# A change to a kernel

A Trainium2 kernel in raw Bass for eight cores. Each change is traced through the code before it is run; then its result is given, and at the end why.

## The inputs

From the reference program:

~~~python
D_MODEL = 1024
BATCH = 1
SEQ = 512
DEPTH = 1
GRID_W = 64
CTX_LEN = 256
N_HEADS = 8
QK_NOPE_DIM = 128
ROPE_DIM = 64
V_HEAD_DIM = 128
QK_HEAD_DIM = QK_NOPE_DIM + ROPE_DIM
Q_LORA_RANK = 256
KV_LORA_RANK = 128
ROPE_BASE = 10000.0
ATTN_SCALE = QK_HEAD_DIM ** -0.5
Q_BLOCK = 128
POOL_WINDOWS = (2, 4, 8, 16)
POOL_GROUPS = 4
POOL_WIDTH = D_MODEL
POOL_GROUP_DIM = POOL_WIDTH // POOL_GROUPS
N_BRANCHES = 2
KV_IN = KV_LORA_RANK + ROPE_DIM
Q_OFF = KV_IN
POOL_OFF = Q_OFF + Q_LORA_RANK
GATE_OFF = POOL_OFF + POOL_WIDTH
IN_WIDTH = GATE_OFF + N_BRANCHES * D_MODEL
PEER_HEADS = 8
N_KEYS = 128
N_EXPERTS = N_KEYS * N_KEYS
PEER_QDIM = 256
PEER_HALF = PEER_QDIM // 2
PEER_TOPK = 16
TOKEN_CHUNK = 128
EPS = 1e-6
kernel_name = "hybrid_mla_pool_peer_dit_block"
_drawn_inputs = setup_inputs
def setup_inputs(seed: int = 0) -> dict:
    key = jax.random.key(seed)
    ks = jax.random.split(key, 22)
    f32 = jnp.float32
    def nrm(k, shape, scale):
        return jax.random.normal(k, shape, f32) * scale
    def gain(k, shape):
        return 1.0 + 0.1 * jax.random.normal(k, shape, f32)
    return {
        "x": nrm(ks[0], (BATCH, SEQ, D_MODEL), 1.0),
        "c": nrm(ks[1], (BATCH, D_MODEL), 1.0),
        "ctx": nrm(ks[2], (BATCH, CTX_LEN, D_MODEL), 1.0),
        "c_ctx": nrm(ks[3], (D_MODEL,), 1.0),
        "w_ada": nrm(ks[4], (DEPTH, D_MODEL, 6 * D_MODEL), 0.5 * D_MODEL ** -0.5),
        "b_ada": nrm(ks[5], (DEPTH, 6 * D_MODEL), 0.01),
        "g_mix_pre": gain(ks[6], (DEPTH, D_MODEL)),
        "g_mix_post": gain(ks[7], (DEPTH, D_MODEL)),
        "g_ffn_pre": gain(ks[8], (DEPTH, D_MODEL)),
        "g_ffn_post": gain(ks[9], (DEPTH, D_MODEL)),
        "w_in": nrm(ks[10], (DEPTH, D_MODEL, IN_WIDTH), D_MODEL ** -0.5),
        "g_q_lora": gain(ks[11], (DEPTH, Q_LORA_RANK)),
        "w_uq": nrm(ks[12], (DEPTH, Q_LORA_RANK, N_HEADS * QK_HEAD_DIM), Q_LORA_RANK ** -0.5),
        "g_kv_lora": gain(ks[13], (DEPTH, KV_LORA_RANK)),
        "w_ukv": nrm(ks[14], (DEPTH, KV_LORA_RANK, N_HEADS * (QK_NOPE_DIM + V_HEAD_DIM)), KV_LORA_RANK ** -0.5),
        "w_pool": nrm(ks[15], (DEPTH, POOL_GROUPS, POOL_GROUP_DIM, POOL_GROUP_DIM), POOL_GROUP_DIM ** -0.5),
        "pool_scale": gain(ks[16], (DEPTH, POOL_WIDTH)),
        "w_out": nrm(ks[17], (DEPTH, D_MODEL, D_MODEL), D_MODEL ** -0.5),
        "peer_wq": nrm(ks[18], (DEPTH, D_MODEL, PEER_HEADS * PEER_QDIM), D_MODEL ** -0.5),
        "peer_keys": nrm(ks[19], (DEPTH, 2, N_KEYS, PEER_HALF), PEER_HALF ** -0.5),
        "peer_u": nrm(ks[20], (DEPTH, N_EXPERTS, D_MODEL), D_MODEL ** -0.5),
        "peer_v": nrm(ks[21], (DEPTH, N_EXPERTS, D_MODEL), D_MODEL ** -0.5),
    }
def setup_inputs(seed=0):
    import zlib
    import numpy as np
    out = dict(_drawn_inputs(seed))
    spreads = {}
    factors = {'g_q_lora': 3.154}
    for name, (base, spread) in spreads.items():
        noise = np.random.default_rng([zlib.crc32(name.encode()), seed]).standard_normal(out[name].shape)
        drawn = base * np.exp(spread * noise) if base else spread * noise
        out[name] = __import__('jax').numpy.asarray(drawn.astype(out[name].dtype))
    for name, factor in factors.items():
        out[name] = (out[name] * factor).astype(out[name].dtype)
    return out
~~~

## The kernel

This version passes the check below. Parts that the changes do not touch are left out, as marked.

~~~python
import concourse.bass as bass
from concourse import mybir
from contextlib import ExitStack
F32 = mybir.dt.float32
U32 = mybir.dt.uint32
ALU = mybir.AluOpType
ACT = mybir.ActivationFunctionType
AX = mybir.AxisListType
CORES = 8
P = 128
D = 1024
KC = D // P
# ... lines 13 to 17 left out
OWN = T // CORES
PAD = 8
SPAN = OWN + 2 * PAD
MINE = slice(PAD, PAD + OWN)
H = 8
# ... lines 23 to 26 left out
SCALE = float(QDIM) ** -0.5
WINDOWS = (2, 4, 8, 16)
PH = 8
HG = PH // 2
NK = 128
TOPK = 16
SLOTS = HG * TOPK
EPS = 1e-6
CHUNK = 2 * D
# ... lines 36 to 50 left out
for _k, _w in TABLES.items():
    TAB_AT[_k] = _n
    _n += _w
NTAB = _n
SAME = {"iota": TOPK, "inv_count": len(WINDOWS) * OWN, "inside": SPAN}
SAME_AT = {}
_n = 0
for _k, _w in SAME.items():
    SAME_AT[_k] = _n
    _n += _w
NSAME = _n
# ... lines 62 to 68 stand in the diff
        name, _, n = item.partition("*")
        for _ in range(int(n or 1)):
            stream.append((name, seen.get(name, 0), "dve" if name == "ada_rows" else "pe"))
            seen[name] = seen.get(name, 0) + 1
    return stream
STREAM = _stream()
AT = {(n, i): at for at, (n, i, _) in enumerate(STREAM)}
# ... lines 76 to 86 stand in the diff
class Steps:
    def __init__(self, eng, sem):
        self.eng, self.sem, self.n = eng, sem, 0
    def add(self, ins):
        ins.then_inc(self.sem, 1)
        self.n = self.n + 1
    def sync(self):
        self.eng.wait_ge(self.sem, self.n)
    def link(self, ins):
        self.add(ins)
        self.sync()
def build(nc, a, out):
    ctx = ExitStack()
    with ctx:
        arena_bytes = nc.sbuf_bytes_remaining // 64 * 64
        ctx.enter_context(nc.sbuf_tensor("arena", [P, arena_bytes // 4], F32))
# ... lines 103 to 115 left out
        sb = Region(0)
# ... lines 117 to 145 left out
        o_rs = sb("o_rs", [P, 1])
# ... lines 147 to 151 left out
        idx = sb("idx", [P, SLOTS], U32)
        dot = sb("dot", [P, SLOTS])
        gel = sb("gel", [P, SLOTS])
        gate = sb("gate", [P, HG, TOPK])
        gsum = sb("gsum", [P, HG])
        grec = sb("grec", [P, HG])
# ... lines 158 to 192 left out
        RING_AT = sb.at
        sb = Region(p_t_start)
# ... lines 195 to 198 left out
        sb = Region(silu_bc_start)
# ... lines 200 to 206 left out
        sb = Region(START)
# ... lines 208 to 211 left out
        sb = Region(kv_start)
# ... lines 213 to 217 left out
        sb = Region(EARLY)
# ... lines 219 to 222 left out
        sb = Region(EARLY)
# ... lines 224 to 228 left out
        q_t = [sb(f"q_t{b}", [P, 2, P]) for b in range(2)]
        s_sb = [sb(f"s_sb{b}", [P, 2, NK]) for b in range(HG)]
        s_work = sb("s_work", [P, 2, NK])
        cand = sb("cand", [P, TOPK, TOPK])
        cand_work = sb("cand_work", [P, TOPK * TOPK])
        cand8 = sb("cand8", [P, 8, 8])
        top = sb("top", [P, 2, TOPK])
        top_i = sb("top_i", [P, 2, TOPK], U32)
        best = sb("best", [P, TOPK])
        pos = sb("pos", [P, TOPK], U32)
        pos_half = sb("pos_half", [P, 2, TOPK], U32)
# ... lines 240 to 252 stand in the diff
        RING = (arena_bytes - RING_AT) // (4 * CHUNK)
        ring = [sb(f"ring{b}", [P, CHUNK]) for b in range(RING)]
        ps = ctx.enter_context(nc.psum_tensor("ps", [P, 8, 512], F32))
        def bank(n, w=512):
            return ps[:, n, 0:w]
        def banks2(n, w):
            return ps[:, n:n + 2, :].rearrange("p a b -> p (a b)")[:, 0:w]
        def tiles(n, w=OWN):
            return ps[:, n, 0:KC * w].rearrange("p (k t) -> p k t", t=w)
        def col(name, n=0):
            return cols[:, COL_AT[name] + n:COL_AT[name] + n + 1]
# ... lines 264 to 269 left out
        def chunk(name, i, parts):
            w = a[name].shape[2]
            return ring[AT[name, i] % RING][:, 0:w].rearrange("p (a b) -> p a b", a=parts)
        def sem(name):
            return ctx.enter_context(nc.semaphore(name))
# ... lines 275 to 279 left out
        ring_in = [sem(f"ring_in{b}") for b in range(RING)]
        rows_in = [sem(f"rows_in{b}") for b in range(RING)]
        pe_used, dve_used, v_used = sem("pe_used"), sem("dve_used"), sem("v_used")
        dve_step, act_step, pool_step = sem("dve_step"), sem("act_step"), sem("pool_step")
# ... lines 284 to 308 left out
            sem, ("gates_ready", "gp_ready", "mrg_tok_ready", "mrg_turned", "mrg_ready"))
        y_tok_ready, y_turned = sem("y_tok_ready"), sem("y_turned")
        y_sq_ready, y_sum_done, y_std_ready, x_mid_ready = map(
            sem, ("y_sq_ready", "y_sum_done", "y_std_ready", "x_mid_ready"))
        xm_part_ready = sem("xm_part_ready")
        xm_sq_ready, xm_sum_done, xm_std_ready = map(sem, ("xm_sq_ready", "xm_sum_done", "xm_std_ready"))
        hf_ready, hf_turned, hf_tok_ready = sem("hf_ready"), sem("hf_turned"), sem("hf_tok_ready")
        q_tok_ready, q_turned = sem("q_tok_ready"), sem("q_turned")
        late_in, silu_gate_ready, gate_rows_done = map(sem, ("late_in", "silu_gate_ready", "gate_rows_done"))
        gate_in = [sem(f"gate_in{n}") for n in range(len(ENDS))]
        gcol_ready, gdiag_ready, final_rows_done, final_rows_ready = map(
# ... lines 320 to 328 stand in the diff
            sem, ("o_sq_ready", "o_sum_done", "o_std_ready", "out_ready", "out_stored"))
        NCH = len(STREAM)
        def wait_free(eng, at):
            before = at - RING
            if before < 0:
                return
            if before >= NCH:
                eng.wait_ge(v_used, before - NCH + 1)
            else:
                eng.wait_ge(pe_used if STREAM[before][2] == "pe" else dve_used, _use_count(before))
        def wait_chunk(eng, name, i):
            at = AT[name, i]
            eng.wait_ge(ring_in[at % RING], 16 * (at // RING + 1))
        def wait_used(eng, name, i):
            eng.wait_ge(pe_used, _use_count(AT[name, i]))
        block = ctx.enter_context(nc.Block())
        @block.sync
        def _(sp):
            for at, (name, i, _) in enumerate(STREAM):
                if at == 1:
                    sp.dma_start(w_kv[:, :, :], a["w_kv"]).then_inc(kv_w_in, 16)
                if at in X_BEFORE:
                    b = X_BEFORE.index(at)
                    sp.dma_start(x_t[:, 2 * b:2 * b + 2, :].rearrange("p k t -> p (k t)"), a["x_t"][b]).then_inc(x_in[b], 16)
# ... lines 353 to 360 stand in the diff
        def _(pool):
            step = Steps(pool, pool_step)
            g = nc.gpsimd
            g.memset(ones[:, :], 1.0).then_inc(ones_ready, 1)
            pool.wait_ge(ones_ready, 1)
            g.affine_select(ident[:, :], ones[:, :], pattern=[[-1, P]], compare_op=ALU.is_equal, fill=0.0, base=0,
                            channel_multiplier=1).then_inc(ident_ready, 1)
            g.memset(silu[:, :, :], 0.0).then_inc(silu_cleared, 1)
            for i in range(4):
                pool.wait_ge(x_in[i], 16)
            step.link(g.tensor_copy(x_own[:, :, :], x_t[:, :, MINE]))
# ... lines 372 to 376 left out
            step.link(g.tensor_tensor(h_in[:, :, :], h_own[:, :, :], inside, ALU.mult))
            step.link(g.tensor_tensor(win[0][:, :, 1:SPAN], h_in[:, :, 0:SPAN - 1], h_in[:, :, 1:SPAN], ALU.add))
            lo, hi, sh, cur = 1, SPAN, 1, 0
            for n in range(len(WINDOWS)):
                step.link(g.tensor_tensor(h_pool[:, n, :, :], win[cur][:, :, MINE],
                                          inv[:, n, :].unsqueeze(1).to_broadcast([P, KC, OWN]), ALU.mult))
                g.tensor_tensor(h_pool[:, n, :, :], h_pool[:, n, :, :], h_in[:, :, MINE],
                                ALU.subtract).then_inc(h_pool_ready, 1)
                if n < len(WINDOWS) - 1:
                    nl, nh = lo + sh, hi - sh
                    step.link(g.tensor_tensor(win[1 - cur][:, :, nl:nh], win[cur][:, :, nl - sh:nh - sh],
                                              win[cur][:, :, nl + sh:nh + sh], ALU.add))
                    lo, hi, sh, cur = nl, nh, 2 * sh, 1 - cur
            pool.wait_ge(gates_ready, 2)
            pool.wait_ge(rows_copied, 2)
            g.tensor_tensor(gates[:, 1, :], gates[:, 1, :], scale_row[:, :], ALU.mult).then_inc(gp_ready, 1)
            for s in range(SLOTS):
                at = NCH + s
                if s == SLOTS // 2:
                    pool.wait_ge(gcol_ready, 2)
                    g.tensor_copy(silu_gate[:, :, :], silu[:, :, 0:1].to_broadcast([P, KC, OWN])).then_inc(silu_gate_ready, 1)
                    g.tensor_tensor(gcol_diag[:, :, :], ident[:, :].unsqueeze(1).to_broadcast([P, KC, P]),
                                    gcol_ffn[:, :].unsqueeze(2).to_broadcast([P, KC, P]), ALU.mult).then_inc(gdiag_ready, 1)
# ... lines 400 to 433 stand in the diff
            f = nc.scalar.activation
            act.dma_start(small[:, :], a["small"]).then_inc(small_in, 16)
            act.dma_start(same_rows[0:2, :], a["rows"]).then_inc(rows_loaded, 16)
            act.wait_ge(ones_ready, 1)
            f(spare[:, 0:1], ones[:, 0:1], ACT.Silu)
            act.wait_ge(small_turned, 1)
            act.wait_ge(silu_cleared, 1)
            f(silu[:, :, 0:2], bank(6, SMALL_N).rearrange("p (k s) -> p k s", s=2), ACT.Silu).then_inc(silu_ready, 1)
            f(cols[:, :], ps[:, 6, SMALL_N:SMALL_N + NCOLS], ACT.Copy).then_inc(cols_ready, 1)
            f(spare[:, 1:2], ones[:, 0:1], ACT.Sqrt)
# ... lines 444 to 477 left out
            for at in (0, QUARTER):
                f(shift_kv[at:at + 1, 0:LAT], ps[at:at + 1, 2, 2 * KV_W:2 * KV_W + LAT], ACT.Copy).then_inc(shift_kv_ready, 1)
                f(shift_kv[at:at + 1, LAT:], ps[at:at + 1, 3, 2 * KV_W:2 * KV_W + ROPE], ACT.Copy).then_inc(shift_kv_ready, 1)
# ... lines 481 to 549 left out
            act.dma_start(late_rows[0:2, :], a["late_rows"]).then_inc(late_in, 16)
            for s in range(SLOTS):
# ... lines 552 to 555 left out
                if s == SLOTS - 8:
                    act.wait_ge(final_rows_done, 1)
                    f(x_mid_tok[:, :], bank(4), ACT.Copy).then_inc(final_rows_ready, 1)
                    f(gcol_row[:, :], bank(5), ACT.Copy).then_inc(final_rows_ready, 1)
            f(spare[:, 2:3], col("eps"), ACT.Sqrt)
            for side, done, n in ((0, acc_left, 1), (1, v_used, SLOTS)):
                act.wait_ge(done, n)
                w = slice(side * D // 4, (side + 1) * D // 4)
                f(y_sq.rearrange("p k t -> p (k t)")[:, w], bank(2 + side, D // 4), ACT.Square,
                  accum_out=o_ss[:, side:side + 1]).then_inc(o_sq_ready, 1)
# ... lines 566 to 568 left out
        def _(dve):
# ... lines 570 to 591 left out
            def mod_rows(i):
                if i == 0:
                    dve.wait_ge(silu_row_ready, 1)
                wait_chunk(dve, "ada_rows", i)
                rows = chunk("ada_rows", i, 2)
                for n in range(2):
                    m = BLOCKS[2 * i + n]
                    ins = v.scalar_tensor_tensor(out=rows[:, n, :], in0=rows[:, n, :], scalar=1.0, in1=silu_row[:, :],
                                                 op0=ALU.mult, op1=ALU.mult, accum_out=modf_raw[:, m:m + 1])
                    if n == 0:
                        step.add(ins)
                    else:
                        ins.then_inc(dve_used, 1)
            dve.wait_ge(cols_ready, 1)
            for k in range(KC):
                dve.wait_ge(mod_done, k + 1)
                both = bada[:, 0:2 * KC].rearrange("p (w k) -> p w k", w=2)[:, :, k:k + 1].to_broadcast([P, 2, 2])
                v.tensor_tensor(modc[:, k, :, :], ps[:, 7, 0:4].rearrange("p (w s) -> p w s", w=2),
                                both, ALU.add).then_inc(mod_copied, 1)
                dve.wait_ge(mod_copied, k + 1)
                v.tensor_scalar(a_mix[:, k, :], modc[:, k, 1, :], 1.0, col("g_mix_pre", k),
                                ALU.add, ALU.mult).then_inc(a_mix_ready, 1)
                dve.wait_ge(a_mix_ready, k + 1)
                dve.wait_ge(kv_w_in, 16)
                for s in range(2):
                    v.tensor_scalar(w_kva[:, k, s, :], w_kv[:, k, :], a_mix[:, k, s:s + 1], None,
                                    ALU.mult).then_inc(w_kva_ready, 1)
# ... lines 619 to 623 left out
                if k == KC - 2:
                    dve.wait_ge(x_std_ready, 1)
                    step.link(v.reciprocal(own_rs[:, :], x_std[:, 0:SPAN]))
                    v.tensor_tensor(h_own[:, :, :], x_t[:, :, 0:SPAN], own_rs[:, :].unsqueeze(1).to_broadcast([P, KC, SPAN]),
                                    ALU.mult).then_inc(xn_ready, 1)
# ... lines 629 to 631 left out
            v.reciprocal(x_rs[:, :], ps[:, 1, C:C + KT]).then_inc(x_rs_ready, 1)
            step.link(v.tensor_scalar(gq_scaled[:, :], colv("g_q"), SCALE, None, ALU.mult))
            mod_rows(3)
            def mod_vector(n):
                dve.wait_ge(dve_used, 4 * n + 4)
                step.sync()
                at = slice(n * KC, (n + 1) * KC)
                step.link(v.tensor_tensor(modf[:, at], modf_raw[:, at], bada[:, (2 + n) * KC:(3 + n) * KC], ALU.add))
# ... lines 640 to 642 left out
            for n in range(KT // 2):
                v.tensor_tensor(kv_sb[:, 2 * n:2 * n + 2, :], bank(2 + n, 2 * KV_W).rearrange("p (a w) -> p a w", w=KV_W),
                                x_rs[:, 2 * n:2 * n + 2].unsqueeze(2).to_broadcast([P, 2, KV_W]),
                                ALU.mult).then_inc(kv_copied, 1)
# ... lines 647 to 652 left out
            for half in range(2):
                step.add(v.tensor_tensor(pairs(rot_a[:, :, :])[:, :, :, half, :],
                                         pairs(kv_sb[:, 0:LT, LAT:])[:, :, :, half, :], cos, ALU.mult))
            for half in range(2):
                step.add(v.tensor_tensor(pairs(rot_b[:, :, :])[:, :, :, half, :],
                                         pairs(kv_sb[:, 0:LT, LAT:])[:, :, :, 1 - half, :],
                                         pairs(sin)[:, :, :, half, :], ALU.mult))
            dve.wait_ge(kv_std_ready, 1)
            step.link(v.reciprocal(kv_rs[:, :], kv_std[:, :]))
            v.tensor_tensor(ckvn[:, :, :], kv_sb[:, :, 0:LAT], kv_rs[:, :].unsqueeze(2).to_broadcast([P, KT, LAT]),
                            ALU.mult).then_inc(ckvn_ready, 1)
            dve.wait_ge(cq_std_ready, 1)
            step.link(v.reciprocal(tok_rs[:, :], tok_std[:, :]))
            for k in range(2):
                v.scalar_tensor_tensor(out=cqn[:, k, :], in0=ps[:, 1, k * OWN:(k + 1) * OWN], scalar=gq_scaled[:, k:k + 1],
                                       in1=tok_rs[:, :], op0=ALU.mult, op1=ALU.mult).then_inc(cqn_ready, 1)
# ... lines 669 to 678 left out
            for half in range(2):
                step.add(v.tensor_tensor(pairs(qr_swap[:, :, :])[:, :, :, half, :], pairs(raw)[:, :, :, 1 - half, :],
                                         pairs(sin)[:, :, :, half, :], ALU.mult))
            for half in range(2):
                step.add(v.tensor_tensor(pairs(qr_tok[:, :, :])[:, :, :, half, :], pairs(raw)[:, :, :, half, :], cos, ALU.mult))
# ... lines 684 to 688 left out
            v.tensor_scalar(q_lat[:, :], bank(0), col("g_kv"), None, ALU.mult).then_inc(q_lat_ready, 1)
# ... lines 690 to 693 left out
            def norm_rows(qt):
                dve.wait_ge(exp_ready, qt + 1)
                step.link(v.reciprocal(rinv[:, qt:qt + 1], rsum[:, qt:qt + 1]))
                v.tensor_scalar(prob[qt][:, :], prob[qt][:, :], rinv[:, qt:qt + 1], None, ALU.mult).then_inc(prob_ready, 1)
# ... lines 698 to 715 left out
            v.tensor_scalar(o_lat[:, :], bank(0), col("g_kv"), None, ALU.mult).then_inc(o_lat_ready, 1)
            gt_m = mod_vector(0)
            step.link(v.tensor_tensor(gcol_mix[:, :], gt_m, colv("g_mix_post"), ALU.mult))
            dve.wait_ge(gates_ready, 2)
            wait_used(dve, "uv", 0)
            step.add(v.tensor_tensor(attn_g[:, :], bank(1), gates[:, 0, :], ALU.mult))
            wait_used(dve, "w_pool", 0)
            dve.wait_ge(gp_ready, 1)
            step.link(v.tensor_tensor(pool_g[:, :], bank(2), gates[:, 1, :], ALU.mult))
# ... lines 725 to 731 left out
            step.link(v.tensor_tensor(y_n[:, :, :], tiles(5), per_feature(gcol_mix[:, :]), ALU.mult))
            dve.wait_ge(y_std_ready, 1)
            step.link(v.reciprocal(tok_rs[:, :], tok_std[:, :]))
            step.link(v.tensor_tensor(y_n[:, :, :], y_n[:, :, :], per_token(tok_rs[:, :]), ALU.mult))
# ... lines 736 to 738 left out
            step.link(v.scalar_tensor_tensor(out=a_ffn[:, :], in0=sc_f, scalar=1.0, in1=colv("g_ffn_pre"),
                                             op0=ALU.add, op1=ALU.mult))
# ... lines 741 to 743 left out
            step.link(v.tensor_tensor(y_n[:, :, :], x_mid[:, :, :], per_feature(a_ffn[:, :]), ALU.mult))
            dve.wait_ge(xm_std_ready, 1)
            step.link(v.reciprocal(tok_rs[:, :], tok_std[:, :]))
            step.link(v.tensor_tensor(y_n[:, :, :], y_n[:, :, :], per_token(tok_rs[:, :]), ALU.mult))
# ... lines 748 to 751 left out
            def expert_ids(hg, first, n=TOPK):
                at = slice(first, first + 8)
# ... lines 754 to 760 left out
                for p in range(2):
                    step.add(v.tensor_tensor(pick[:, p, at, 0:n], pick[:, p, at, 0:n],
                                             top_i[:, p, 0:n].unsqueeze(1).to_broadcast([P, 8, n]), ALU.mult))
                step.sync()
                step.link(v.tensor_reduce(sel[:, :, at], pick[:, :, at, 0:n], AX.X, ALU.add))
                ids = slice(hg * TOPK + first, hg * TOPK + first + 8)
                v.scalar_tensor_tensor(out=idx[:, ids], in0=sel[:, 0, at], scalar=float(NK),
                                       in1=sel[:, 1, at], op0=ALU.mult, op1=ALU.add).then_inc(idx_ready, 1)
            def first_eight():
# ... lines 770 to 780 left out
                step.link(v.max(best[:, 0:8], cf))
                step.link(v.max_index(pos[:, 0:8], best[:, 0:8], cf))
                expert_ids(0, 0, 8)
            def route(hg):
# ... lines 785 to 805 left out
                step.link(v.max(best[:, 0:8], cf))
# ... lines 807 to 812 left out
                step.link(v.max(best[:, 8:16], cand_work[:, :]))
# ... lines 814 to 818 left out
            def gate_norm(hg):
                dve.wait_ge(gate_exp, hg + 1)
                step.link(v.reciprocal(grec[:, hg:hg + 1], gsum[:, hg:hg + 1]))
                step.link(v.tensor_scalar(gate[:, hg, :], gate[:, hg, :], grec[:, hg:hg + 1], None, ALU.mult))
            def expert_dot(s):
                dve.wait_ge(rows_in[s % RING], 16 * (s // RING + 1))
                u = ring[(NCH + s) % RING][:, 0:D]
                v.scalar_tensor_tensor(out=u, in0=u, scalar=1.0, in1=hf_tok[:, :], op0=ALU.mult, op1=ALU.mult,
                                       accum_out=dot[:, s:s + 1]).then_inc(dot_ready, 1)
            def expert_weight(s):
                dve.wait_ge(gelu_ready, s + 1)
                if s >= 4:
                    dve.wait_ge(v_used, s - 3)
                v.tensor_scalar(diag[s % 4][:, :], fold[:, 0:OWN], gel[:, s:s + 1], gate[:, s // TOPK, s % TOPK:s % TOPK + 1],
                                ALU.mult, ALU.mult).then_inc(diag_ready, 1)
            for s in range(SLOTS):
                if s in ROUTE_BEFORE:
                    hg = ROUTE_BEFORE.index(s)
                    if hg == 0:
# ... lines 838 to 851 stand in the diff
                                        ALU.mult).then_inc(gcol_ready, 1)
# ... lines 853 to 875 stand in the diff
                w = slice(side * D // 4, (side + 1) * D // 4)
                step.add(v.tensor_tensor(gcol_row[:, w], bank(2 + side, D // 4), gcol_row[:, w], ALU.mult))
            dve.wait_ge(o_std_ready, 1)
            step.link(v.reciprocal(o_rs[:, :], o_std[:, :]))
# ... lines 880 to 890 stand in the diff
            def products(dst, weights, moving, n=KC):
                for k in range(n):
                    ins = mm(dst, weights(k), moving(k), start=(k == 0), stop=(k == n - 1))
                return ins
            def token_sums(dst, sq):
                return products(dst, lambda k: ones[:, :], lambda k: sq[:, k, :])
            def square_totals():
                pe.wait_ge(sq_added, KC)
                mm(bank(0), ones[:, :], sq_all[:, 0:T], start=True, stop=True)
                mm(bank(1, C), ones[:, :], sq_all[:, T:KEYS], start=True, stop=True).then_inc(x_sum_done, 1)
            def turn_x_std():
                pe.wait_ge(x_std_ready, 1)
                for t in range(KT):
                    ins = mm(ps[:, 1, C + t:C + t + 1], x_std[0:1, t * P:(t + 1) * P], ones[0:1, 0:1], start=True, stop=True)
                ins.then_inc(x_std_turned, 1)
            def mix_mod(k):
# ... lines 907 to 910 left out
                for j in range(KC):
                    q = slice((j % 4) * QUARTER, (j % 4 + 1) * QUARTER)
                    ins = mm(ps[q, 5 + k % 2, 0:2 * P], silu[:, j, :], w[:, j, :], start=(j < 4), stop=(j >= 4),
                             tile_position=(0, q.start))
                ins.then_inc(pe_used, 1)
            def mix_mod_turn(k):
# ... lines 917 to 919 left out
                for n in range(2):
                    ins = mm(ps[:, 7, 2 * n:2 * n + 2], mod_row[k % 2][:, n * P:(n + 1) * P], colv("quarter"),
                             start=True, stop=True)
                ins.then_inc(mod_done, 1)
            def kv_product(k):
                pe.wait_ge(w_kva_ready, 2 * k + 2)
                for t in range(KT):
                    mm(ps[:, 2 + t // 2, (t % 2) * KV_W:(t % 2 + 1) * KV_W], x_t[:, k, t * P:(t + 1) * P],
                       w_kva[:, k, int(t >= LT), :], start=(k == 0 and t % 2 == 0), stop=False, skip_group_check=True)
                for s, at in enumerate((0, QUARTER)):
                    for bank_n, w in ((2, slice(0, LAT)), (3, slice(LAT, KV_W))):
                        ins = mm(ps[at:at + 1, bank_n, 2 * KV_W:2 * KV_W + w.stop - w.start], modc[:, k, 0, s:s + 1],
                                 w_kv[:, k, w], start=False, stop=False, skip_group_check=True, tile_position=(0, at))
                return ins
            def kv_shift():
                pe.wait_ge(shift_kv_ready, 4)
                for t in range(KT):
                    at = 0 if t < LT else QUARTER
                    ins = mm(ps[:, 2 + t // 2, (t % 2) * KV_W:(t % 2 + 1) * KV_W], x_std[at:at + 1, t * P:(t + 1) * P],
                             shift_kv[at:at + 1, :], start=False, stop=True, skip_group_check=True, tile_position=(at, 0))
# ... lines 940 to 942 left out
            for n in range(SMALL_W):
                ins = nc.tensor.transpose(ps[:, 6, n * SMALL_N:(n + 1) * SMALL_N], small[:, n * P:(n + 1) * P],
# ... lines 945 to 948 left out
            mm(bank(7, NSAME), ones[0:1, :], same_rows[0:1, P + D // 2:], start=True, stop=True)
            mm(bank(4), same_rows[0:2, 0:P], same_rows[0:2, P:P + D // 2], start=True, stop=True).then_inc(rows_spread, 1)
            pe.wait_ge(silu_spread, 1)
            for k in range(KC):
                ins = mm(ps[:, 2 + k // 4, (k % 4) * P:(k % 4 + 1) * P], silu_bc[:, k, :], ident[:, :], start=True, stop=True)
# ... lines 954 to 971 left out
            def project(name, i, bank_n, at, tokens):
                wait_chunk(pe, name, i)
                w = chunk(name, i, KC)
                for k in range(KC):
                    for half in range(2):
                        ins = mm(ps[half * OWN:(half + 1) * OWN, bank_n, at:at + P], tokens(k), w[:, k, half * P:(half + 1) * P],
                                 start=(k == 0), stop=(k == KC - 1), tile_position=(0, half * OWN))
                ins.then_inc(pe_used, 1)
            def keep_warm(n):
                for _ in range(n):
                    mm(bank(0, P), ones[:, :], ident[:, :], start=True, stop=True)
# ... lines 983 to 1016 left out
            for b, ws in ((0, slice(0, H // 2 * P)), (1, slice(H // 2 * P, w_half))):
                for k in range(2):
                    for half in range(2):
                        ins = mm(ps[half * OWN:(half + 1) * OWN, b, 0:ws.stop - ws.start], cqn[:, k, :],
                                 chunk("uq", k, 1)[:, 0, half * w_half + ws.start:half * w_half + ws.stop],
                                 start=(k == 0), stop=(k == 1), tile_position=(0, half * OWN))
# ... lines 1023 to 1032 left out
            for m in range(H):
                hs = slice(m * OWN, (m + 1) * OWN)
                ins = mm(ps[:, 0, hs], chunk("uk", 0, H)[:, m // 2 + m % 2 * (H // 2), :], qn[:, hs], start=True, stop=True)
            ins.then_inc(pe_used, 1)
            def scores(first):
# ... lines 1038 to 1040 left out
                def parts(qt):
                    return [(bank(2 * (qt % 2) + b, ks.stop - ks.start), ks) for b, ks in ((0, slice(0, T)), (1, slice(T, KEYS)))]
                for qt in both:
                    for dst, ks in parts(qt):
                        mm(dst, q_lat[:, qt * P:(qt + 1) * P], ckv_t[:, ks], start=True, stop=False)
                for b in range(2):
                    for qt in both:
                        dst, ks = parts(qt)[b]
                        rot = slice(qt % 2 * ROPE, (qt % 2 + 1) * ROPE)
                        ins = mm(dst, qr[rot, qt // 2, :], kr_t[rot, ks], start=False, stop=True, tile_position=(rot.start, 0))
# ... lines 1051 to 1084 left out
            for h in range(H):
                half, m = h % 2, 2 * (h % (H // 2)) + h // (H // 2)
                ins = mm(ps[half * OWN:(half + 1) * OWN, 1, (h // 2) * P:(h // 2 + 1) * P], o_lat[:, m * OWN:(m + 1) * OWN],
                         chunk("uv", 0, H)[:, h, :], start=True, stop=True, tile_position=(0, half * OWN))
# ... lines 1089 to 1092 left out
            for g in range(len(WINDOWS)):
                for k in range(2):
                    for half in range(2):
                        ins = mm(ps[half * OWN:(half + 1) * OWN, 2, g * P:(g + 1) * P], pooled[:, 2 * g + k, :],
                                 w[:, 2 * g + k, half * P:(half + 1) * P], start=(k == 0), stop=(k == 1),
                                 tile_position=(0, half * OWN))
# ... lines 1099 to 1110 left out
            mm(bank(7, OWN), ones[:, :], xm_part[:, :], start=True, stop=True).then_inc(xm_sum_done, 1)
# ... lines 1112 to 1114 left out
            for hg in range(HG):
# ... lines 1116 to 1124 left out
                if hg >= 2:
                    pe.wait_ge(sc_copied, hg - 1)
                for p in range(2):
                    ins = mm(ps[:, 6 + hg % 2, p * NK:(p + 1) * NK], q_t[hg % 2][:, p, :], keys[:, p, :],
                             start=True, stop=True)
                ins.then_inc(sc_done, 1)
                if hg == 0:
                    pe.wait_ge(hf_ready, 2)
                    for k in range(KC):
                        ins = nc.tensor.transpose(banks2(0, D)[:, k * P:(k + 1) * P],
                                                  hfd[:, k, :, :].rearrange("p a t -> p (a t)"), ident[:, :])
# ... lines 1136 to 1147 stand in the diff
                                 start=(s == 0), stop=(s == SLOTS - 1), tile_position=(0, half * OWN))
                    if s == SLOTS - 1 and side == 0:
                        ins.then_inc(acc_left, 1)
                ins.then_inc(v_used, 1)
                for _ in range(WARM.get(s, 0)):
                    mm(bank(7, P), ones[:, :], ident[:, :], start=True, stop=True)
                if s == SLOTS - 10:
                    pe.wait_ge(gdiag_ready, 1)
                    for k in range(KC):
                        half, at = k // 4, (k % 4) * P
                        mm(ps[half * OWN:(half + 1) * OWN, 4, at:at + P], x_mid[:, k, :], ident[:, :], start=True, stop=True,
                           tile_position=(0, half * OWN))
                        ins = mm(ps[half * OWN:(half + 1) * OWN, 5, at:at + P], ones[:, 0:OWN], gcol_diag[:, k, :],
# ... lines 1161 to 1181 stand in the diff
    span = [t % T for t in range(lo, hi)]
    rest = [t for t in range(T) if t not in set(span)]
    inside = np.array([0 <= t < T for t in range(lo, hi)], np.float32)
    return np.array(span + rest), inside
def _tables(core):
    import numpy as np
    f = np.float32
    order, inside = _order(core)
    grid_w, n_freq = 64, ROPE // 4
    inv_freq = (f(10000.0) ** (-np.arange(n_freq, dtype=f) / f(n_freq))).astype(f)
    place = np.stack([order // grid_w, order % grid_w], axis=1).astype(f)
    ang = place[:, :, None] * inv_freq
    cos, sin = np.cos(ang).astype(f).reshape(T, ROPE // 2), np.sin(ang).astype(f)
    sin = np.stack([-sin, sin], axis=2).reshape(T, ROPE)
    mine = core * OWN + np.arange(OWN)
    inv = np.stack([1.0 / (np.minimum(mine + w // 2, T) - np.maximum(mine - w // 2, 0)) for w in WINDOWS]).astype(f)
    tabs = {
        "rot_cos": cos.reshape(LT, P, ROPE // 2).transpose(1, 0, 2).reshape(P, -1),
        "rot_sin": sin.reshape(LT, P, ROPE).transpose(1, 0, 2).reshape(P, -1),
        "rot_q": np.tile(np.concatenate([cos[MINE], sin[MINE]], axis=1), (2, 1)),
    }
    alike = {"iota": np.arange(TOPK), "inv_count": inv.reshape(-1), "inside": inside}
    return (np.ascontiguousarray(np.concatenate([tabs[n] for n in TABLES], axis=1).astype(f)),
            np.concatenate([alike[n] for n in SAME]).astype(f))
def _layout(x, c, ctx, c_ctx, w_ada, b_ada, g_mix_pre, g_mix_post, g_ffn_pre, g_ffn_post, w_in, g_q_lora, w_uq,
            g_kv_lora, w_ukv, w_pool, pool_scale, w_out, peer_wq, peer_keys, peer_u, peer_v):
    import numpy as np
    def chunks(w):
        n = w.shape[1] // 256
        return w.reshape(KC, P, n, 256).transpose(2, 1, 0, 3).reshape(n, P, KC * 256)
    def vec(t):
        return t.reshape(-1, P).T
    win = w_in[0]
    q_off, pool_off, gate_off = KV_W, KV_W + 256, KV_W + 256 + D
    uq = w_uq[0].reshape(2, P, 2, H // 2, QDIM)
    uq = np.concatenate([uq[..., :P].reshape(2, P, 2, -1), uq[..., P:].reshape(2, P, 2, -1)], axis=-1)
    ukv = w_ukv[0].reshape(LAT, H, 2 * P)
    cols = np.concatenate([vec(b_ada[0]), vec(g_mix_pre[0]), vec(g_mix_post[0]), vec(g_ffn_pre[0]), vec(g_ffn_post[0]),
                           vec(g_q_lora[0]), vec(g_kv_lora[0]),
                           np.full((P, 1), EPS, np.float32),
                           (np.arange(P)[:, None] % QUARTER == np.arange(2)[None, :]).astype(np.float32)], axis=1)
    cond = np.stack([vec(c[0]), vec(c_ctx)], axis=-1).reshape(P, 2 * KC)
    small = np.concatenate([cond, cols, np.zeros((P, SMALL_W * SMALL_N - 2 * KC - NCOLS), np.float32)], axis=1)
    shared = {
        "small": small.reshape(P, SMALL_W, SMALL_N).transpose(2, 1, 0).reshape(SMALL_N, SMALL_W * P),
        "keys": peer_keys[0].transpose(2, 0, 1),
        "w_kv": win[:, 0:KV_W].reshape(KC, P, KV_W).transpose(1, 0, 2),
# ... lines 1229 to 1235 stand in the diff
        "uq": uq.reshape(2, P, H * QDIM),
        "uk": ukv[:, :, 0:P].transpose(2, 1, 0).reshape(1, P, H * LAT),
        "uv": ukv[:, :, P:].reshape(1, P, H * P),
        "w_pool": w_pool[0].reshape(4, 2, P, 2 * P).transpose(2, 0, 1, 3).reshape(1, P, CHUNK),
        "w_out": chunks(w_out[0]),
        "wq": chunks(peer_wq[0].reshape(D, 2, HG, 2, P).transpose(0, 2, 3, 1, 4).reshape(D, -1)),
        "experts": np.concatenate([peer_u[0], peer_v[0].reshape(-1, 2, 2, D // 4).transpose(0, 2, 1, 3).reshape(-1, D)], axis=1),
    }
    shared = {k: np.ascontiguousarray(w) for k, w in shared.items()}
    halves = np.repeat(np.eye(2, dtype=np.float32), OWN, axis=1)
    shared["late_rows"] = np.ascontiguousarray(np.concatenate([halves, b_ada[0][5 * D:].reshape(2, D // 2)[:, FRONT:]], axis=1))
    scale = pool_scale[0].reshape(4, 2, P).transpose(1, 0, 2).reshape(2, D // 2)
    own = []
    for core in range(CORES):
        order, _ = _order(core)
        tokens = np.concatenate([x[0][order], ctx[0]], axis=0)
        tab, alike = _tables(core)
        own.append({"x_t": np.ascontiguousarray(tokens.reshape(KEYS, 4, 2, P).transpose(1, 3, 2, 0).reshape(4, P, 2 * KEYS)),
                    "tab": tab,
                    "rows": np.concatenate([halves, scale, np.stack([alike, np.zeros_like(alike)])], axis=1)})
    return shared, own
def kernel(**inputs):
# ... lines 1258 to 1270 left out
    parts = [r.results[i]["out_0"].reshape(2, OWN, D // 2).transpose(1, 0, 2).reshape(OWN, D) for i in range(CORES)]
    return _np.concatenate(parts, axis=0).reshape(1, T, D)
~~~

## The check

Each version is built for the chip and then run in the instruction-level simulator with its race detector on. The run must end, and the outputs must be finite and agree with the reference within bounds. A version can fail by a data race, a semaphore race, a deadlock, NaN or inf, wrong values, a read of memory that it has not written, or a refusal by the build. The simulator fills memory that was never written with NaN and refuses most reads of bytes that still belong to an earlier tile.

## Change 1, to the kernel above

~~~diff
--- before.py
+++ after.py
@@ -62,7 +62,7 @@
 NROWS = P + D // 2 + NSAME
 _ORDER = ("ada_mix*6 ada_rows ada_mix*2 ada_rows*2 w_lora ada_rows w_gate*2 uq*2 w_gate uk w_gate ada_rows w_gate*2 ada_rows "
           "w_gate*2 ada_rows w_poolx*4 uv w_pool ada_rows w_out*2 ada_rows w_out*2 ada_rows*3 wq*8 "
-          "ada_rows*3")
+          "ada_rows*2")
 def _stream():
     seen, stream = {}, []
     for item in _ORDER.split():
@@ -76,11 +76,10 @@
 X_BEFORE = [1, 2, 4, 5]
 ROUTE_BEFORE = [0, 4, 16, 32]
 AT_ONCE = SLOTS - 6
-LAST = 2
-LATE = [3, 7]
+LATE = [2, 3, 6, 7]
 BLOCKS = [m for m in range(4 * KC) if m - 3 * KC not in LATE]
-FRONT = D // 2 - P
-ENDS = ((0, 4), (4, 6), (6, 8))
+FRONT = D // 4
+ENDS = ((0, 0, 8), (1, 0, 4), (1, 4, 6), (1, 6, 8))
 WARM = {s: 4 for s in range(SLOTS - 9, SLOTS - 4)} | {SLOTS - 4: 3, SLOTS - 3: 3}
 def _use_count(at):
     return sum(1 for _, _, e in STREAM[:at + 1] if e == STREAM[at][2])
@@ -240,13 +239,11 @@
         pick = sb("pick", [P, 2, TOPK, TOPK])
         sel = sb("sel", [P, 2, TOPK])
         x_mid_tok = y_tok
-        idx_last = [[sb(f"idx_last{s}_{n}", [P, 1], U32) for n in range(2)] for s in range(LAST)]
-        idx_side = [sb(f"idx_side{n}", [P, 1], U32) for n in range(2)]
         gcol_row = sb("gcol_row", [P, D // 2])
         assert sb.at <= LATE_END
         sb = Region(START)
         gcol_diag = sb("gcol_diag", [P, KC, P])
-        late_rows = sb("late_rows", [P, 2 * P])
+        late_rows = sb("late_rows", [P, 3 * P])
         silu_gate = sb("silu_gate", [P, KC, OWN])
         assert sb.at <= START_END
         sb = Region(RING_AT)
@@ -320,9 +317,6 @@
             sem, ("gcol_ready", "gdiag_ready", "final_rows_done", "final_rows_ready"))
         q_t_ready, sc_done, sc_copied = sem("q_t_ready"), sem("sc_done"), sem("sc_copied")
         logits_ready, gate_exp, idx_ready = sem("logits_ready"), sem("gate_exp"), sem("idx_ready")
-        idx_last_ready, idx_side_ready = sem("idx_last_ready"), sem("idx_side_ready")
-        v_last_in = [sem(f"v_last_in{n}") for n in range(LAST - 1)]
-        v_side_in = [sem(f"v_side_in{n}") for n in range(2)]
         dot_ready, gelu_ready, diag_ready = sem("dot_ready"), sem("gelu_ready"), sem("diag_ready")
         acc_left = sem("acc_left")
         o_sq_ready, o_sum_done, o_std_ready, out_ready, out_stored = map(
@@ -353,8 +347,8 @@
                 wait_free(sp, at)
                 w = a[name].shape[2]
                 sp.dma_start(ring[at % RING][:, 0:w], a[name][i]).then_inc(ring_in[at % RING], 16)
-            for n, w in ((0, slice(0, FRONT)), (1, slice(FRONT, D // 2))):
-                sp.wait_ge(out_ready, n + 1)
+            for n, w in ((2, slice(0, FRONT + P)), (3, slice(FRONT + P, D // 2))):
+                sp.wait_ge(out_ready, n)
                 sp.dma_start(out[:, w], x_mid_tok[:, w]).then_inc(out_stored, 16)
             sp.wait_ge(out_stored, 32)
         @block.gpsimd
@@ -400,34 +394,14 @@
                 if s % 8 == 0:
                     pool.wait_ge(idx_ready, s // 8 + 1)
                 wait_free(pool, at)
-                if s >= SLOTS - LAST:
-                    continue
                 g.indirect_dma_start(out=ring[at % RING][:, :], out_offset=None, in_=a["experts"],
                                      in_offset=bass.IndirectOffsetOnAxis(ap=idx[:, s:s + 1], axis=0),
                                      ).then_inc(rows_in[s % RING], 16)
-            halves = a["experts"].rearrange("e (t d) -> (e t) d", t=2)
-            pool.wait_ge(idx_last_ready, 2 * LAST)
-            for l in range(LAST):
-                s = SLOTS - LAST + l
-                g.indirect_dma_start(out=ring[(NCH + s) % RING][:, 0:D], out_offset=None, in_=halves,
-                                     in_offset=bass.IndirectOffsetOnAxis(ap=idx_last[l][0][:, :], axis=0),
-                                     ).then_inc(rows_in[s % RING], 16)
-            for l in range(LAST - 1):
-                s = SLOTS - LAST + l
-                g.indirect_dma_start(out=ring[(NCH + s) % RING][:, D:2 * D], out_offset=None, in_=halves,
-                                     in_offset=bass.IndirectOffsetOnAxis(ap=idx_last[l][1][:, :], axis=0),
-                                     ).then_inc(v_last_in[l], 16)
-            quarters = a["experts"].rearrange("e (t d) -> (e t) d", t=4)
-            pool.wait_ge(idx_side_ready, 2)
-            for side in range(2):
-                at = D + side * D // 2
-                g.indirect_dma_start(out=ring[(NCH + SLOTS - 1) % RING][:, at:at + D // 2], out_offset=None, in_=quarters,
-                                     in_offset=bass.IndirectOffsetOnAxis(ap=idx_side[side][:, :], axis=0),
-                                     ).then_inc(v_side_in[side], 16)
-            wait_free(pool, NCH + SLOTS)
-            for n, (lo, hi) in enumerate(ENDS):
+            for n, (b, lo, hi) in enumerate(ENDS):
                 w = slice(lo * 2 * P, hi * 2 * P)
-                g.dma_start(ring[(NCH + SLOTS) % RING][:, w], a["gate_end"][:, w]).then_inc(gate_in[n], 16)
+                if lo == 0:
+                    wait_free(pool, NCH + SLOTS + b)
+                g.dma_start(ring[(NCH + SLOTS + b) % RING][:, w], a["gate_end"][b][:, w]).then_inc(gate_in[n], 16)
         @block.scalar
         def _(act):
             step = Steps(act, act_step)
@@ -838,14 +812,14 @@
                         first_eight()
                     route(hg)
                     if hg == 0:
-                        for i in range(12, 15):
+                        for i in range(12, 14):
                             mod_rows(i)
-                        dve.wait_ge(dve_used, 15)
+                        dve.wait_ge(dve_used, 14)
                         step.sync()
                         def front(t):
-                            return t.rearrange("p (h k) -> p h k", h=2)[:, :, 0:3]
+                            return t.rearrange("p (h k) -> p h k", h=2)[:, :, 0:2]
                         def late(t):
-                            return t.rearrange("p (h k) -> p h k", h=2)[:, :, 3:4]
+                            return t.rearrange("p (h k) -> p h k", h=2)[:, :, 2:4]
                         at = slice(3 * KC, 4 * KC)
                         step.link(v.tensor_tensor(front(modf[:, at]), front(modf_raw[:, at]), front(bada[:, 5 * KC:6 * KC]), ALU.add))
                         v.tensor_tensor(front(gcol_ffn[:, :]), front(modf[:, at]), front(colv("g_ffn_post")),
@@ -853,23 +827,11 @@
                         v.tensor_copy(late(gcol_ffn[:, :]), late(colv("g_ffn_post"))).then_inc(gcol_ready, 1)
                         dve.wait_ge(hf_tok_ready, 1)
                     gate_norm(hg)
-                    if hg == HG - 1:
-                        dve.wait_ge(idx_ready, 2 * HG)
-                        for l in range(LAST):
-                            of = SLOTS - LAST + l
-                            for n in range(2):
-                                v.tensor_scalar(idx_last[l][n][:, :], idx[:, of:of + 1], 2.0, float(n), ALU.mult,
-                                                ALU.add).then_inc(idx_last_ready, 1)
-                        for side in range(2):
-                            v.tensor_scalar(idx_side[side][:, :], idx[:, SLOTS - 1:SLOTS], 4.0, 2.0 + side, ALU.mult,
-                                            ALU.add).then_inc(idx_side_ready, 1)
                 expert_dot(s)
                 if 0 < s <= AT_ONCE:
                     expert_weight(s - 1)
-                if AT_ONCE <= s < SLOTS - LAST:
+                if s >= AT_ONCE:
                     expert_weight(s)
-            for s in range(SLOTS - LAST, SLOTS):
-                expert_weight(s)
             dve.wait_ge(final_rows_ready, 2)
             for side in range(2):
                 dve.wait_ge(o_sq_ready, side + 1)
@@ -880,11 +842,12 @@
             w = slice(0, FRONT)
             v.scalar_tensor_tensor(out=x_mid_tok[:, w], in0=gcol_row[:, w], scalar=o_rs[:, :], in1=x_mid_tok[:, w],
                                    op0=ALU.mult, op1=ALU.add).then_inc(out_ready, 1)
-            w = slice(FRONT, D // 2)
-            dve.wait_ge(gate_rows_done, 1)
-            step.link(v.scalar_tensor_tensor(out=gcol_row[:, w], in0=bank(0, P), scalar=o_rs[:, :], in1=gcol_row[:, w],
-                                             op0=ALU.mult, op1=ALU.mult))
-            v.tensor_tensor(x_mid_tok[:, w], gcol_row[:, w], x_mid_tok[:, w], ALU.add).then_inc(out_ready, 1)
+            for b, done in ((0, 1), (1, len(ENDS))):
+                w = slice(FRONT + b * P, FRONT + (b + 1) * P)
+                dve.wait_ge(gate_rows_done, done)
+                step.link(v.scalar_tensor_tensor(out=gcol_row[:, w], in0=ps[:, 0, b * P:(b + 1) * P], scalar=o_rs[:, :],
+                                                 in1=gcol_row[:, w], op0=ALU.mult, op1=ALU.mult))
+                v.tensor_tensor(x_mid_tok[:, w], gcol_row[:, w], x_mid_tok[:, w], ALU.add).then_inc(out_ready, 1)
         @block.tensor
         def _(pe):
             mm = nc.tensor.matmul
@@ -1136,12 +1099,8 @@
                     ins.then_inc(hf_turned, 1)
             for s in range(SLOTS):
                 pe.wait_ge(diag_ready, s + 1)
-                if SLOTS - LAST <= s < SLOTS - 1:
-                    pe.wait_ge(v_last_in[s - SLOTS + LAST], 16)
                 rows = ring[(NCH + s) % RING][:, D:2 * D]
                 for side in range(2):
-                    if s == SLOTS - 1:
-                        pe.wait_ge(v_side_in[side], 16)
                     for half in range(2):
                         at = side * D // 2 + half * D // 4
                         ins = mm(ps[half * OWN:(half + 1) * OWN, 2 + side, 0:D // 4], diag[s % 4][:, :], rows[:, at:at + D // 4],
@@ -1161,21 +1120,21 @@
                                  start=True, stop=True, tile_position=(0, half * OWN))
                     ins.then_inc(final_rows_done, 1)
                     pe.wait_ge(late_in, 16)
-                    mm(bank(0, P), late_rows[0:2, 0:P], late_rows[0:2, P:2 * P], start=True, stop=False, skip_group_check=True)
+                    mm(bank(0, 2 * P), late_rows[0:2, 0:P], late_rows[0:2, P:3 * P], start=True, stop=False, skip_group_check=True)
             pe.wait_ge(fold_ready, 2)
             pe.wait_ge(o_sq_ready, 1)
             mm(bank(6, 1), fold[:, :], o_ss[:, 0:1], start=True, stop=False)
             pe.wait_ge(o_sq_ready, 2)
             mm(bank(6, 1), fold[:, :], o_ss[:, 1:2], start=False, stop=True).then_inc(o_sum_done, 1)
             pe.wait_ge(silu_gate_ready, 1)
-            w = ring[(NCH + SLOTS) % RING].rearrange("p (k h f) -> p k h f", k=KC, h=2)
-            for n, (lo, hi) in enumerate(ENDS):
+            for n, (b, lo, hi) in enumerate(ENDS):
+                w = ring[(NCH + SLOTS + b) % RING].rearrange("p (k h f) -> p k h f", k=KC, h=2)
                 pe.wait_ge(gate_in[n], 16)
                 for k in range(lo, hi):
                     for half in range(2):
-                        ins = mm(ps[half * OWN:(half + 1) * OWN, 0, 0:P], silu_gate[:, k, :], w[:, k, half, :], start=False,
+                        ins = mm(ps[half * OWN:(half + 1) * OWN, 0, b * P:(b + 1) * P], silu_gate[:, k, :], w[:, k, half, :], start=False,
                                  stop=(k == KC - 1), skip_group_check=True, tile_position=(0, half * OWN))
-            ins.then_inc(gate_rows_done, 1)
+                ins.then_inc(gate_rows_done, 1)
 def _order(core):
     import numpy as np
     lo, hi = core * OWN - PAD, (core + 1) * OWN + PAD
@@ -1229,7 +1188,7 @@
         "ada_mix": w_ada[0][:, 0:2 * D].reshape(KC, P, 2, KC, P).transpose(3, 1, 0, 2, 4).reshape(KC, P, CHUNK),
         "ada_rows": (w_ada[0][:, 2 * D:].T.reshape(4 * KC, P, D)[BLOCKS].reshape(-1, 2, P, D).transpose(0, 2, 1, 3)
                      .reshape(-1, P, CHUNK)),
-        "gate_end": (w_ada[0][:, 5 * D:].reshape(KC, P, 2, D // 2)[..., FRONT:].transpose(1, 0, 2, 3).reshape(P, CHUNK)),
+        "gate_end": (w_ada[0][:, 5 * D:].reshape(KC, P, 2, 4, P)[..., 2:4, :].transpose(3, 1, 0, 2, 4).reshape(2, P, CHUNK)),
         "w_lora": chunks(win[:, q_off:pool_off]),
         "w_poolx": chunks(win[:, pool_off:gate_off]),
         "w_gate": chunks(win[:, gate_off:]),
~~~

### Trace

1. The diff, in order.
- `_ORDER`: the last `ada_rows*3` becomes `*2`, so `NCH` drops by one.
- `LATE` is now four blocks and `FRONT` is 256. `ENDS` has four triples (b, lo, hi). `LAST` is gone.
- `idx_last` and `idx_side` are removed. `late_rows` grows from 2P to 3P in the START region.
- The index semaphores, `v_last_in` and `v_side_in` are removed.
- SP stores at `out_ready` 2 and 3, with widths 384 and 128.
- Pool gathers whole rows for all 64 slots, then loads `gate_end` into ring entries NCH+64 and NCH+65.
- DVE: `mod_rows` 12 and 13, new `front`/`late` slices, no index arithmetic, expert weights inside the loop, two gated tail blocks.
- PE: waits removed, bank 0 holds 256 columns, and `gate_rows_done` is incremented in each `ENDS` trip.
- Host: `gate_end` becomes (2, P, CHUNK).

2. Stream count. The `ada_rows` items are 1+2+1+1+1+1+1+1+3+2 = 14. `BLOCKS` drops m-24 in {2,3,6,7}, leaving 28 blocks, two per chunk: 14 chunks. Chunk 11 still covers blocks 22 and 23, so `mod_vector(2)`, which waits for `dve_used` 12, has its data. Chunks 12 and 13 give blocks 24, 25, 28, 29. `front` selects k 0:2 of each half: 0, 1, 4, 5. `dve.wait_ge(dve_used, 14)` equals the new total, and `step.sync()` covers the n=0 halves. The counts agree.

3. Can a first gather meet a slot whose chunk is not consumed? `wait_free` for s = RING-1 has before = NCH-1, the last `ada_rows`, so it waits for `dve_used` 14. DVE issues `mod_rows(12)` and `mod_rows(13)` before `expert_dot(0)`, and those need only SP's loads. No cycle appears there.

4. Whole-row gathers. The guard `if s >= SLOTS - LAST: continue` is gone, so each s does +16 on `rows_in[s % RING]`. The removed `v_last_in` and `v_side_in` waits protected separately loaded V parts. Now PE's V read waits for `diag_ready` s+1, behind `gelu_ready` s+1 (consumed by `expert_weight`) and the dot, whose own wait is `rows_in[s % RING] >= 16*(s//RING+1)`. The full 16 means all bytes have landed, including columns D:2D. ACT's four lines of gelu waits are left out but unchanged. `idx_ready` for s=63 is 8, and its total is 2*HG = 8. The removed index tiles have no remaining printed reader.

5. Weight order. At s=1, weight 0. At s=30, weight 29. At s=58, both weight 57 and weight 58. At s=59..63, weight s. Each of 64 appears once. Could this deadlock with ACT's stop at s=56? ACT waits for `final_rows_done`, which PE gives after slot 54. That needs `diag_ready` 55, issued by DVE in trip 55 with gelu 54. PE also needs `gdiag_ready`, given by Pool at s=32, and `late_in`, whose load ACT issues before its loop. `expert_weight(63)` waits for `v_used` 60, which needs diag 59. This chain closes.

6. Gate loads. Entries 64 and 65 past NCH go to different ring slots. `if lo == 0` waits for both b=0 and b=1, with `v_used` thresholds 65-RING and 66-RING. The later pieces (1,4,6) and (1,6,8) follow the b=1 wait on Pool. The previous occupant's dot precedes its diag and V products, so the slot is free. The four `gate_in` semaphores take 16 each and PE waits on each one.

7. Host layouts. The reshape (KC,P,2,4,P)[...,2:4,:] gives axes k,p,h,b,f, and transpose(3,1,0,2,4) gives b,p,k,h,f. Each row is 8*2*128 = 2048, matching PE's `"p (k h f)"`. Late bias is `[:, 256:]`, 256 wide. With halves 128, a row is 384 = 3P. `late_rows` is loaded over exactly those columns. The three START tiles become 4096+1536+2048 = 7680 bytes, up 512. `START_END` is in left-out lines, so no total can be formed.

8. SP output. DVE raises `out_ready` to 1 after columns 0:256, 2 after 256:384, and 3 after 384:512. SP's first store covers 0:384 at 2 and the second covers 384:512 at 3. `out_stored` reaches 32. Each store sees finished columns.

9. Bank 0 contents. `mm(bank(0, 2 * P), ..., start=True` writes all 256 columns on 128 partitions; every following gate matmul has start=False. The bits are set by the bias matmul, so both column blocks accumulate onto it. No second `start=True` in bank 0 occurs in the printed tail; WARM writes bank 7. The arithmetic is right: late `gcol_row` is g_ffn_post times the accumulator, multiplied by the gate and `o_rs`.

10. Who holds bank 0 during the tail? PE trip n=0, (0,0,8), issues 16 matmuls into columns 0:128, and its last makes `gate_rows_done` 1. Trip n=1, (1,0,4), waits only `gate_in[1] >= 16`, then writes `ps[..., 0, 128:256]`. DVE's b=0 trip is `wait_ge(gate_rows_done, 1)` followed by `scalar_tensor_tensor(... in0=ps[:, 0, 0:P] ...)`. Does anything make PE wait for that read? PE's only waits after n=0 are `gate_in[1]`, `[2]` and `[3]`, all raised by DMAs that themselves wait only on `v_used`. Does anything make DVE wait for PE to finish? Its threshold is 1, not 4. `o_std_ready` comes from the sum in bank 6, before the gate matmuls.

11. The bytes are disjoint (0:512 against 512:1024 per partition), but both lie in 2 KiB bank 0. The DVE read spans 128 partitions; the PE halves write partitions 0-63 and 64-127, hence every quadrant. The Trainium skill's PSUM page says two engines on one bank and quadrant collide even at disjoint columns, with an error and wrong read data. PE has 8 matmuls at n=1 and 4 each at n=2 and n=3 that may run during the read. In the kernel before the change, one increment after all gate matmuls preceded DVE's only bank 0 read.

12. The b=1 trip waits for `gate_rows_done` 4, after PE's last write, so that read is ordered. The neighbouring tail reads of banks 2 and 3 wait for `o_sq_ready` side+1, which separates them from ACT's Square in the same bank. Bank 0 at b=0 has no such edge.

13. Weighing. Slot reuse, semaphore totals, gather completion and layout all close by count. The one fault is the unordered DVE read of bank 0 beside PE's writes to it for b=1. No wait orders it on any schedule, and the likely timing overlaps it. The forecast is a PSUM bank conflict; a pass remains possible only if the detector judges the pair by bytes alone.

Verdict before the run: it fails with a data race (chance of passing: 23 in 100).

### Result

The version failed with a data race.

~~~text
PsumBankConflict: PSUM bank conflict (core 0): DVE READ(ps) and the earlier PE WRITE(ps) both use PSUM bank 0, partitions 0-31, and nothing orders them: the earlier instruction is PE instruction #1093 and engine DVE is only synchronized with PE instructions through #1082.
Prior Instruction I-3053 :  PE Matmult out=[dt.float32@ps_set+128:[[4096, 64], [1, 128]]] in=[dt.float32@ring7_176_set+1280:[[2048, 128], [1, 128]], dt.float32@silu_gate_168_set+320:[[512, 128], [1, 64]]] start_tensor_calc=False stop_tensor_calc=False tile_size=(128, 64) tile_position=(0, 0) 
Current Instruction I-1740 : DVE TensorScalarPtr wait:S[gate_rows_done]>=1 out=[dt.float32@gcol_row_165_set+256:[[512, 128], [1, 128]]] in=[dt.float32@ps_set:[[4096, 128], [1, 128]], dt.float32@o_rs_78_set:[[1, 128], [1, 1]], dt.float32@gcol_row_165_set+256:[[512, 128], [1, 128]]] op0=AluOpType.mult reverse0=False op1=AluOpType.mult reverse1=False apply_transpose=False is_tensor_scalar_addr=False is_scalar_tensor_tensor=True is_tensor_tensor_scan=False negate_second_output=False  update:S[dve_step]++1
~~~

## Trying a fix

Steps 10 and 11 found this fault. DVE's read waits for `gate_rows_done` 1, matmul #1082, the last of the b=0 set. Matmul #1093, k=5 of `ENDS` trip (1, 4, 6), writes offset 128 in bank 0. A second bank keeps the early read.

~~~diff
--- before.py
+++ after.py
@@ -846,5 +846,5 @@
                 w = slice(FRONT + b * P, FRONT + (b + 1) * P)
                 dve.wait_ge(gate_rows_done, done)
-                step.link(v.scalar_tensor_tensor(out=gcol_row[:, w], in0=ps[:, 0, b * P:(b + 1) * P], scalar=o_rs[:, :],
+                step.link(v.scalar_tensor_tensor(out=gcol_row[:, w], in0=bank(b, P), scalar=o_rs[:, :],
                                                  in1=gcol_row[:, w], op0=ALU.mult, op1=ALU.mult))
                 v.tensor_tensor(x_mid_tok[:, w], gcol_row[:, w], x_mid_tok[:, w], ALU.add).then_inc(out_ready, 1)
@@ -1121,5 +1121,7 @@
                     ins.then_inc(final_rows_done, 1)
                     pe.wait_ge(late_in, 16)
-                    mm(bank(0, 2 * P), late_rows[0:2, 0:P], late_rows[0:2, P:3 * P], start=True, stop=False, skip_group_check=True)
+                    for b in range(2):
+                        mm(bank(b, P), late_rows[0:2, 0:P], late_rows[0:2, (b + 1) * P:(b + 2) * P], start=True, stop=False,
+                           skip_group_check=True)
             pe.wait_ge(fold_ready, 2)
             pe.wait_ge(o_sq_ready, 1)
@@ -1133,5 +1135,5 @@
                 for k in range(lo, hi):
                     for half in range(2):
-                        ins = mm(ps[half * OWN:(half + 1) * OWN, 0, b * P:(b + 1) * P], silu_gate[:, k, :], w[:, k, half, :], start=False,
+                        ins = mm(ps[half * OWN:(half + 1) * OWN, b, 0:P], silu_gate[:, k, :], w[:, k, half, :], start=False,
                                  stop=(k == KC - 1), skip_group_check=True, tile_position=(0, half * OWN))
                 ins.then_inc(gate_rows_done, 1)
~~~

Block b now owns bank b, each seeded by its own bias matmul with start=True. The read of bank 0 at count 1 follows every write there; bank 1 is read at count 4. Bank 1 last held the `hf_tok` transposes, whose copy precedes `expert_dot(0)` through `hf_tok_ready`, hence slot 54. The copy and some other uses of bank 1 are in left-out lines, which is the main risk. No SBUF is added. Chance of passing: 90 in 100.

The patched version passed the check.

The run confirms that no unordered pair is left in the simulator, the left-out users of bank 1 included; it was not run on a chip. The patch cures the fault: DVE's read for b=0 shares its bank with no product still being written, and its read for b=1 waits for count 4. No wait is added, so the early read stays. The price is a second PSUM bank and one more bias matmul. That `hf_tok` was the last user of bank 1 was a guess at left-out lines.

## Why change 1 failed

The deciding rule comes from the message and the Trainium skill's PSUM page: two engines may not use one PSUM bank and quadrant unordered, even at disjoint columns. Before the change the single `gate_rows_done` increment stood after the whole `ENDS` loop, so the tail's read of bank 0 followed every gate product. By that page a chip is harmed too when the accesses overlap: a collision error and mostly wrong read data.

The trace in hindsight. Steps 10 and 11 decided it: threshold 1, PE held back only by `gate_in`, one bank, all quadrants.

Step 11 is false in "DVE's only bank 0 read": DVE also reads `bank(0)` for `q_lat` and `o_lat`. It is the only such read in the tail.

The failing result settles step 13's doubt whether the detector judges by bytes alone: it judges by bank and partitions. It also settles the space sum that step 7 left open because `START_END` is not printed, since the build got through to the simulator. Step 4 rested partly on left-out ACT lines. The patched version passed, so the check found no second fault behind the first.

To carry over. When one completion count on PSUM results is split into per-block counts so that a reader can start early, check that the blocks still being written lie in another bank (or other quadrants), not merely in other columns, or that a wait holds their writes until the read is done.
